# A change to a kernel

A Trainium2 kernel in Tile for eight cores. Each change is traced through the code before it is run; then its result is given, and at the end why.

## The reference

~~~python
import math
import jax, jax.numpy as jnp
from jax import lax
import numpy as np
D_MODEL = 1024
BATCH = 1
SEQ = 4096
DEPTH = 2
N_HEADS = 16
N_KV_HEADS = 4
HEAD_DIM = 64
GROUP = N_HEADS // N_KV_HEADS
ATTN_WIDTH = N_HEADS * HEAD_DIM
KV_WIDTH = N_KV_HEADS * HEAD_DIM
WINDOW = 128
BLOCK = 128
ATTN_IN = 2 * ATTN_WIDTH + 2 * KV_WIDTH
POOL_WIDTH = D_MODEL
POOL_WINDOWS = (2, 4, 8, 16)
N_POOL_GROUPS = len(POOL_WINDOWS)
POOL_GC = POOL_WIDTH // N_POOL_GROUPS
POOL_IN = 2 * POOL_WIDTH
N_MIXERS = 2
N_A = (DEPTH + 1) // 2
N_B = DEPTH // 2
EPS = 1e-6
kernel_name = "hybrid_swa_sink_multiscale_pool"
def rmsnorm(x, g):
    xf = x.astype(jnp.float32)
    y = xf * lax.rsqrt(jnp.mean(xf * xf, axis=-1, keepdims=True) + EPS)
    return (y * g.astype(jnp.float32)).astype(x.dtype)
def swa_with_sinks(q, k, v, sinks):
    B, S = q.shape[0], q.shape[1]
    nb = S // BLOCK
    qb = q.reshape(B, nb, BLOCK, N_KV_HEADS, GROUP, HEAD_DIM)
    def band(t):
        tb = t.reshape(B, nb, BLOCK, N_KV_HEADS, HEAD_DIM)
        prev = jnp.pad(tb, ((0, 0), (1, 0), (0, 0), (0, 0), (0, 0)))[:, :-1]
        return jnp.concatenate([prev, tb], axis=2)
    kc, vc = band(k), band(v)
    s = jnp.einsum('bnqhgd,bnkhd->bnhgqk', qb, kc).astype(jnp.float32)
    s = s * (1.0 / math.sqrt(HEAD_DIM))
    qi = jnp.arange(BLOCK)[:, None]
    kj = jnp.arange(2 * BLOCK)[None, :]
    diff = qi + BLOCK - kj
    in_band = (diff >= 0) & (diff < WINDOW)
    not_pad = (jnp.arange(nb)[:, None, None] > 0) | (kj[None] >= BLOCK)
    valid = in_band[None] & not_pad
    s = jnp.where(valid[None, :, None, None], s, -jnp.inf)
    sink = sinks.astype(jnp.float32).reshape(N_KV_HEADS, GROUP)[:, :, None, None]
    m = jnp.maximum(jnp.max(s, axis=-1, keepdims=True), sink)
    p = jnp.exp(s - m)
    denom = jnp.sum(p, axis=-1, keepdims=True) + jnp.exp(sink - m)
    p = (p / denom).astype(v.dtype)
    o = jnp.einsum('bnhgqk,bnkhd->bnqhgd', p, vc)
    return o.reshape(B, S, ATTN_WIDTH)
def attn_layer(h, w_in, sinks, w_out):
    B, S, _ = h.shape
    proj = h @ w_in
    q, k, v, z = jnp.split(proj, [ATTN_WIDTH, ATTN_WIDTH + KV_WIDTH, ATTN_WIDTH + 2 * KV_WIDTH], axis=-1)
    q = q.reshape(B, S, N_KV_HEADS, GROUP, HEAD_DIM)
    k = k.reshape(B, S, N_KV_HEADS, HEAD_DIM)
    v = v.reshape(B, S, N_KV_HEADS, HEAD_DIM)
    o = swa_with_sinks(q, k, v, sinks)
    return (o * jax.nn.silu(z)) @ w_out
def multiscale_pool(u):
    B, S, _ = u.shape
    uf = u.astype(jnp.float32).reshape(B, S, N_POOL_GROUPS, POOL_GC)
    cs = jnp.pad(jnp.cumsum(uf, axis=1), ((0, 0), (1, 0), (0, 0), (0, 0)))
    outs = []
    for gi, w in enumerate(POOL_WINDOWS):
        c = cs[:, :, gi]
        lower = jnp.pad(c[:, :S + 1 - w], ((0, 0), (w - 1, 0), (0, 0)))
        count = jnp.minimum(jnp.arange(1, S + 1), w).astype(jnp.float32)[None, :, None]
        outs.append((c[:, 1:] - lower) / count - uf[:, :, gi])
    return jnp.stack(outs, axis=2).astype(u.dtype)
def pool_layer(h, w_in, w_mix, scale, w_out):
    B, S, _ = h.shape
    u, z = jnp.split(h @ w_in, [POOL_WIDTH], axis=-1)
    p = multiscale_pool(u)
    m = jnp.einsum('bsgc,gcd->bsgd', p, w_mix).reshape(B, S, POOL_WIDTH) * scale
    return (m * jax.nn.silu(z)) @ w_out
def setup_float32(seed: int = 0) -> dict:
    key = jax.random.key(0)
    ks = jax.random.split(key, 12)
    out_scale = 1.0 / math.sqrt(2.0 * DEPTH)
    x = jax.random.normal(ks[0], (BATCH, SEQ, D_MODEL), jnp.float32)
    norm_g = 1.0 + 0.05 * jax.random.normal(ks[1], (DEPTH, D_MODEL), jnp.float32)
    attn_w_in = jax.random.normal(ks[2], (N_A, D_MODEL, ATTN_IN), jnp.float32) * D_MODEL ** -0.5
    attn_sinks = 0.5 * jax.random.normal(ks[3], (N_A, N_HEADS), jnp.float32)
    attn_w_out = jax.random.normal(ks[4], (N_A, ATTN_WIDTH, D_MODEL), jnp.float32) * ATTN_WIDTH ** -0.5 * out_scale
    pool_w_in = jax.random.normal(ks[5], (N_B, D_MODEL, POOL_IN), jnp.float32) * D_MODEL ** -0.5
    pool_w_mix = jax.random.normal(ks[6], (N_B, N_POOL_GROUPS, POOL_GC, POOL_GC), jnp.float32) * POOL_GC ** -0.5
    pool_scale = 1.0 + 0.1 * jax.random.normal(ks[7], (N_B, POOL_WIDTH), jnp.float32)
    pool_w_out = jax.random.normal(ks[8], (N_B, POOL_WIDTH, D_MODEL), jnp.float32) * POOL_WIDTH ** -0.5 * out_scale
    final_g = 1.0 + 0.05 * jax.random.normal(ks[9], (D_MODEL,), jnp.float32)
    return {"x": x, "norm_g": norm_g, "attn_w_in": attn_w_in, "attn_sinks": attn_sinks,
            "attn_w_out": attn_w_out, "pool_w_in": pool_w_in, "pool_w_mix": pool_w_mix,
            "pool_scale": pool_scale, "pool_w_out": pool_w_out, "final_g": final_g}
def reference_float32(x, norm_g, attn_w_in, attn_sinks, attn_w_out, pool_w_in, pool_w_mix,
              pool_scale, pool_w_out, final_g):
    for i in range(DEPTH):
        h = rmsnorm(x, norm_g[i])
        j = i // N_MIXERS
        if i % N_MIXERS == 0:
            y = attn_layer(h, attn_w_in[j], attn_sinks[j], attn_w_out[j])
        else:
            y = pool_layer(h, pool_w_in[j], pool_w_mix[j], pool_scale[j], pool_w_out[j])
        x = x + y.astype(x.dtype)
    return rmsnorm(x, final_g)
_drawn_inputs = setup_float32
def setup_float32(seed=0):
    import zlib
    import numpy as np
    out = dict(_drawn_inputs(seed))
    spreads = {}
    factors = {'norm_g': 2.839, 'attn_sinks': 31.392}
    for name, (base, spread) in spreads.items():
        noise = np.random.default_rng([zlib.crc32(name.encode()), seed]).standard_normal(out[name].shape)
        drawn = base * np.exp(spread * noise) if base else spread * noise
        out[name] = __import__('jax').numpy.asarray(drawn.astype(out[name].dtype))
    for name, factor in factors.items():
        out[name] = (out[name] * factor).astype(out[name].dtype)
    return out
def setup_inputs():
    return {k: jnp.asarray(v).astype(jnp.bfloat16) for k, v in setup_float32(0).items()}
def reference(**inputs):
    out = reference_float32(**{k: v.astype(jnp.float32) for k, v in inputs.items()})
    return jax.tree.map(lambda v: v.astype(jnp.bfloat16), out)
~~~

## The kernel

This version passes the check below.

~~~python
from contextlib import ExitStack
import ml_dtypes
import numpy as np
import concourse.bass as bass
from concourse import mybir
from concourse.libnrt import get_dma_mask_from_physical, logical_to_physical_core_id
BF = mybir.dt.bfloat16
F32 = mybir.dt.float32
U8 = mybir.dt.uint8
ALU = mybir.AluOpType
ACTF = mybir.ActivationFunctionType
AX = mybir.AxisListType
ENG = mybir.EngineType
EPS = 1e-6
NCORE = 8
TOK = 512
NB = 4
D = 1024
KT = 8
WINDOWS = (2, 4, 8, 16)
HALO = 16
PW = 130
def input_shard_spec():
    return {}
def _tables():
    bf = ml_dtypes.bfloat16
    ident = np.eye(128, dtype=np.float32).astype(bf)
    qi = np.arange(128)[:, None]
    kj = np.arange(128)[None, :]
    upper = (kj > qi).astype(np.uint8)
    neg = np.zeros((NCORE, 128, 128), np.float32)
    neg[0] = -1e28
    cur = np.zeros((128, 4, 128), np.float32)
    prev = np.zeros((128, 4, 128), np.float32)
    head = np.zeros((128, 4, 128), np.float32)
    t = np.arange(128)
    for g, w in enumerate(WINDOWS):
        lag = t[None, :] - t[:, None]
        inside = (lag >= 0) & (lag < w)
        eye = lag == 0
        cur[:, g] = inside / w - eye
        head[:, g] = inside / np.minimum(t + 1, w)[None, :] - eye
        prev[:, g] = (lag + 128 < w) / w
    band = 0.5 * np.stack([cur, prev], axis=1)
    first = np.broadcast_to(band[None], (NCORE, *band.shape)).copy()
    first[0, :, 0] = 0.5 * head
    first[0, :, 1] = 0.0
    return ident, upper, neg.astype(bf), band.astype(bf).reshape(128, -1), first.astype(bf).reshape(NCORE, 128, -1)
def _rank_of(arm):
    return arm.logical % NCORE
def _route(arm, rank):
    dst = logical_to_physical_core_id(arm.logical - arm.logical % NCORE + rank, arm.node_id_4)
    return dict(
        pid=dst % NCORE,
        routing_id=arm.pa.rid,
        dma_engine_mask=get_dma_mask_from_physical(arm.pa.phys, dst),
    )
def _arrivals(arm, src, dst):
    base = arm.logical - arm.logical % NCORE
    phys = [logical_to_physical_core_id(base + r, arm.node_id_4) for r in (src, dst)]
    return bin(get_dma_mask_from_physical(*phys)).count("1")
def kernel(tc, ins, outs):
    nc = tc.nc
    out = outs[0]
    ident_np, upper_np, neg_np, band_np, first_np = _tables()
    ident_d = nc.inline_tensor(ident_np, name="c_ident")
    upper_d = nc.inline_tensor(upper_np, name="c_upper")
    neg_d = nc.inline_tensor(neg_np, name="c_neg")
    band_d = nc.inline_tensor(band_np, name="c_band")
    first_d = nc.inline_tensor(first_np, name="c_first")
    pid = nc.sync.partition_id()
    x_blk = ins["x"].rearrange("o (n p) d -> n p (o d)", p=128)
    w_in = ins["attn_w_in"].rearrange("o (k p) n -> p (o k) n", p=128)
    w_out = ins["attn_w_out"].rearrange("o (k p) n -> p (o k) n", p=128)
    p_in = ins["pool_w_in"].rearrange("o (k p) n -> p (o k) n", p=128)
    p_rows = ins["pool_w_in"].rearrange("o (k p) n -> k p (o n)", p=128)[:, :, 0:D]
    p_mix = ins["pool_w_mix"].rearrange("o g (c p) d -> p (o g) c d", p=128)
    p_out = ins["pool_w_out"].rearrange("o (k p) n -> p (o k) n", p=128)
    out_v = out.rearrange("o (r b p) d -> p b r (o d)", r=NCORE, b=NB)
    top = ExitStack()
    wp = top.enter_context(tc.sbuf_pool(name="persist", bufs=1))
    ident = wp.tile([128, 128], BF, name="ident")
    upper = wp.tile([128, 128], U8, name="upper")
    neg = wp.tile([128, 128], BF, name="neg")
    ones = wp.tile([128, 128], BF, name="ones")
    band = wp.tile([128, 2, 4, 128], BF, name="band")
    first = wp.tile([128, 2, 4, 128], BF, name="first")
    gb = wp.tile([128, 3, D], BF, name="gb")
    sink_b = wp.tile([128, 16], BF, name="sink_b")
    sink_f = wp.tile([128, 4, 2, 2], F32, name="sink_f")
    nhalf = wp.tile([128, 1], F32, name="nhalf")
    x1 = wp.tile([128, NB, D], F32, name="x1")
    wz = wp.tile([128, KT, D], BF, name="wz")
    wum = wp.tile([128, KT, D], BF, name="wum")
    halo = wp.tile([128, D], BF, name="halo")
    stat = top.enter_context(tc.sbuf_pool(name="stat", bufs=4))
    junkp = top.enter_context(tc.sbuf_pool(name="junk", bufs=2))
    hp = top.enter_context(tc.sbuf_pool(name="hp", bufs=2))
    psA = top.enter_context(tc.psum_pool(name="psA", bufs=3))
    psT = top.enter_context(tc.psum_pool(name="psT", bufs=1))
    class Norm:
        def __init__(self, halves, g, dst, evac):
            self.halves, self.g, self.dst, self.evac = halves, g, dst, evac
            self.ss = stat.tile([128, 2], F32, name="ss")
            self.n = len(halves)
        def square(self, i):
            src = self.halves[i]
            junk = junkp.tile([128, D], BF, name="junk")
            nc.scalar.activation(junk[:, 0:src.shape[-1]], src, ACTF.Square, accum_out=self.ss[:, i:i + 1])
        def rstd(self):
            ss = self.ss[:, 0:1]
            if self.n == 2:
                sq = stat.tile([128, 1], F32, name="sq")
                nc.vector.tensor_tensor(sq[:], ss, self.ss[:, 1:2], ALU.add)
                ss = sq[:]
            ms = stat.tile([128, 1], F32, name="ms")
            nc.vector.tensor_scalar(ms[:], ss, 1.0 / D, EPS, ALU.mult, ALU.add)
            self.rs = stat.tile([128, 1], F32, name="rs")
            nc.gpsimd.tensor_tensor(self.rs[:], ms[:], nhalf[:], ALU.pow)
        def scale(self):
            self.h = hp.tile([128, D], BF, name="h")
            w = D // self.n
            for i, src in enumerate(self.halves):
                cols = slice(i * w, (i + 1) * w)
                nc.vector.scalar_tensor_tensor(self.h[:, cols], src, self.rs[:], self.g[:, cols], ALU.mult, ALU.mult)
        def transpose(self, pool=None):
            tr = (pool or psT).tile([128, KT, 128], BF, name="tr")
            for k in range(KT):
                nc.tensor.transpose(tr[:, k], self.h[:, k * 128:(k + 1) * 128], ident[:])
            self.evac(self.dst, tr[:])
    nc.gpsimd.memset(nhalf[:], -0.5)
    nc.gpsimd.memset(ones[:], 1.0)
    nc.gpsimd.memset(halo[:], 0.0)
    sched = tc.manual_schedule(engines={ENG.PE, ENG.DVE, ENG.Activation, ENG.Pool})
    sched.__enter__()
    l1 = ExitStack()
    ap = l1.enter_context(tc.sbuf_pool(name="l1", bufs=1))
    ahp = l1.enter_context(tc.sbuf_pool(name="l1h", bufs=2))
    x = ap.tile([128, NB + 1, D], BF, name="x")
    wo = ap.tile([128, KT, D], BF, name="wo")
    QT = ap.tile([128, KT, TOK], BF, name="QT")
    KTt = ap.tile([128, 4, TOK + 128], BF, name="KTt")
    V = ap.tile([128, NB + 1, 256], BF, name="V")
    gate = ap.tile([128, KT, TOK], BF, name="gate")
    GT = ap.tile([128, KT, TOK], BF, name="GT")
    l1w = ExitStack()
    app = l1w.enter_context(tc.sbuf_pool(name="l1w", bufs=1, side="right"))
    hT = app.tile([128, KT, TOK + 128], BF, name="hT")
    wi = app.tile([128, KT, 2560], BF, name="wi")
    wmix = app.tile([128, 4, 2, 256], BF, name="wmix")
    wus = app.tile([128, D], BF, name="wus")
    wusT = app.tile([128, KT, 128], BF, name="wusT")
    wfold = app.tile([128, D], BF, name="wfold")
    scl = app.tile([128, D], BF, name="scl")
    nc.scalar.dma_start(out=ident[:], in_=ident_d[:, :])
    nc.scalar.dma_start(out=upper[:], in_=upper_d[:, :])
    nc.scalar.dma_start(out=sink_b[:], in_=ins["attn_sinks"][0:1, :].broadcast_to([128, 16]))
    nc.scalar.dma_start(out=gb[:, 0], in_=ins["norm_g"][0:1, :].broadcast_to([128, D]))
    def load_x(p):
        src = pid * NB + (3 - p) if p < 4 else (pid * NB + 31) % 32
        nc.sync.dma_start(out=x[:, p], in_=x_blk[bass.ds(src, 1)].rearrange("n p d -> p (n d)"))
    load_x(0)
    load_x(1)
    nc.sync.dma_start(out=wi[:, :, 1280:1536], in_=w_in[:, :, 1280:1536])
    load_x(2)
    load_x(3)
    load_x(4)
    nc.sync.dma_start(out=neg[:], in_=neg_d[bass.ds(pid, 1)].rearrange("n p d -> p (n d)"))
    nc.sync.dma_start(out=wi[:, :, 1024:1280], in_=w_in[:, :, 1024:1280])
    nc.sync.dma_start(out=wi[:, :, 0:512], in_=w_in[:, :, 0:512])
    nc.sync.dma_start(out=wi[:, :, 512:1024], in_=w_in[:, :, 512:1024])
    nc.sync.dma_start(out=wus[:], in_=p_rows[bass.ds(pid, 1)].rearrange("k p n -> p (k n)"))
    nc.sync.dma_start(out=wmix[:], in_=p_mix)
    nc.sync.dma_start(out=scl[:], in_=ins["pool_scale"][0:1, :].broadcast_to([128, D]))
    nc.sync.dma_start(out=wi[:, :, 1536:2048], in_=w_in[:, :, 1536:2048])
    nc.sync.dma_start(out=wi[:, :, 2048:2560], in_=w_in[:, :, 2048:2560])
    nc.sync.dma_start(out=wo[:], in_=w_out)
    nc.sync.dma_start(out=gb[:, 1], in_=ins["norm_g"][1:2, :].broadcast_to([128, D]))
    nc.sync.dma_start(out=wz[:], in_=p_in[:, :, D:])
    nc.sync.dma_start(out=band[:].rearrange("p a g t -> p (a g t)"), in_=band_d[:, :])
    nc.sync.dma_start(out=first[:].rearrange("p a g t -> p (a g t)"), in_=first_d[bass.ds(pid, 1)].rearrange("n p d -> p (n d)"))
    nc.sync.dma_start(out=gb[:, 2], in_=ins["final_g"].rearrange("(o d) -> o d", o=1).broadcast_to([128, D]))
    def acc_tile():
        return psA.tile([128, 512], F32, name="acc")
    def vproj(p):
        acc = acc_tile()
        for k in range(KT):
            nc.tensor.matmul(acc[:, :256], lhsT=hT[:, k, p * 128:(p + 1) * 128], rhs=wi[:, k, 1280:1536], start=k == 0, stop=k == KT - 1)
        nc.vector.tensor_scalar(V[:, p], acc[:, :256], 0.5, None, ALU.mult)
    def kproj(psS, i):
        acc = psS.tile([128, 2, 2, 256], F32, name="S")[:].rearrange("p a b c -> p (a b c)")
        for lo, n in ((0, 512), (512, 128)):
            for k in range(KT):
                nc.tensor.matmul(acc[:, lo:lo + n], lhsT=wi[:, k, 1024 + i * 128:1024 + (i + 1) * 128], rhs=hT[:, k, lo:lo + n], start=k == 0, stop=k == KT - 1)
        for s in range(2):
            r = slice(s * 64, (s + 1) * 64)
            nc.scalar.copy(KTt[0:64, 2 * i + s], acc[r, 0:640])
            nc.vector.tensor_copy(KTt[64:128, 2 * i + s], acc[r, 0:640])
    def qproj(t):
        acc = acc_tile()
        for k in range(KT):
            nc.tensor.matmul(acc[:], lhsT=wi[:, k, t * 128:(t + 1) * 128], rhs=hT[:, k, 0:TOK], start=k == 0, stop=k == KT - 1)
        nc.scalar.mul(QT[:, t], acc[:], 0.125)
    def zproj(kv, half):
        acc = acc_tile()
        cols = slice(half * 256, (half + 1) * 256)
        for j in range(2):
            c = 1536 + (2 * kv + j) * 128
            for k in range(KT):
                nc.tensor.matmul(acc[:, j * 256:(j + 1) * 256], lhsT=wi[:, k, c:c + 128], rhs=hT[:, k, cols], start=k == 0, stop=k == KT - 1)
        th = junkp.tile([128, 512], F32, name="th")
        nc.scalar.activation(th[:], acc[:], ACTF.Tanh, scale=0.5)
        nc.vector.scalar_tensor_tensor(gate[:, 2 * kv:2 * kv + 2, cols], th[:].rearrange("p (j t) -> p j t", j=2), 1.0, acc[:].rearrange("p (j t) -> p j t", j=2), ALU.add, ALU.mult)
    upper_b = upper[:].unsqueeze(1).broadcast_to([128, 4, 128])
    class Unit:
        def __init__(self, n):
            self.n, self.p, self.kv = n, n // 4, n % 4
        def scores(self):
            p, kv = self.p, self.kv
            S = psS.tile([128, 2, 2, 256], F32, name="S")
            for j in range(2):
                for s in range(2):
                    r = slice(s * 64, (s + 1) * 64)
                    q = QT[r, 2 * kv + j, p * 128:(p + 1) * 128]
                    if p == 3:
                        nc.tensor.matmul(S[:, s, j, 128:256], lhsT=ones[r], rhs=neg[r], start=True, stop=False)
                        nc.tensor.matmul(S[:, s, j, 128:256], lhsT=q, rhs=KTt[r, kv, 512:640], start=False, stop=True)
                        nc.tensor.matmul(S[:, s, j, 0:128], lhsT=q, rhs=KTt[r, kv, 384:512], start=True, stop=True)
                    else:
                        nc.tensor.matmul(S[:, s, j], lhsT=q, rhs=KTt[r, kv, p * 128:p * 128 + 256], start=True, stop=True)
            self.S = S[:].rearrange("p s j k -> p (s j) k")
            nc.vector.copy_predicated(self.S[:, :, 0:128], upper_b, self.S[:, :, 128:256])
            nc.vector.tensor_copy(self.S[:, :, 128:129], sink_f[:, kv].rearrange("p s j -> p (s j)").unsqueeze(2))
            self.nm = stat.tile([128, 4], F32, name="nm")
            nc.vector.tensor_reduce(self.nm[:], self.S[:, :, 0:129], AX.X, ALU.max, negate=True)
        def exp(self):
            self.den = stat.tile([128, 4], F32, name="den")
            self.P = ahp.tile([128, 4, PW], BF, name="P")
            for h in range(4):
                nc.scalar.activation(self.P[:, h, 0:129], self.S[:, h, 0:129], ACTF.Exp, bias=self.nm[:, h:h + 1], accum_out=self.den[:, h:h + 1])
        def normalise(self):
            rc = stat.tile([128, 4], F32, name="rc")
            nc.vector.reciprocal(rc[:], self.den[:])
            nc.gpsimd.tensor_tensor(self.P[:, :, 0:128], self.P[:, :, 0:128], rc[:].unsqueeze(2).broadcast_to([128, 4, 128]), ALU.mult)
        def transpose(self):
            tr = psT.tile([128, KT, 128], BF, name="tr")
            for h in range(4):
                nc.tensor.transpose(tr[:, h], self.P[:, h, 0:128], ident[:])
            PT = ahp.tile([128, 4, 128], BF, name="PT")
            nc.scalar.copy(PT[:], tr[:, 0:4])
            self.Pc = ahp.tile([128, 4, 128], BF, name="Pc")
            self.Pp = ahp.tile([128, 4, 128], BF, name="Pp")
            nc.gpsimd.affine_select(self.Pp[:], PT[:], [[0, 4], [-1, 128]], ALU.is_gt, 0.0, base=0, channel_multiplier=1)
            nc.gpsimd.affine_select(self.Pc[:], PT[:], [[0, 4], [1, 128]], ALU.is_ge, 0.0, base=0, channel_multiplier=-1)
        def values(self):
            p, kv = self.p, self.kv
            O = acc_tile()
            for prev in (True, False):
                for s in range(2):
                    r = slice(s * 64, (s + 1) * 64)
                    rhs = (self.Pp if prev else self.Pc)[:, 2 * s:2 * s + 2]
                    nc.tensor.matmul(O[r, 0:256], lhsT=V[:, p + 1 if prev else p, kv * 64:(kv + 1) * 64], rhs=rhs, start=prev, stop=not prev)
            cols = slice(p * 128, (p + 1) * 128)
            nc.vector.tensor_tensor(GT[:, 2 * kv:2 * kv + 2, cols], O[:, 0:256].rearrange("p (j q) -> p j q", j=2), gate[:, 2 * kv:2 * kv + 2, cols], ALU.mult)
    def outproj(p, n):
        acc = acc_tile()
        for t in range(8):
            nc.tensor.matmul(acc[:], lhsT=GT[:, t, p * 128:(p + 1) * 128], rhs=wo[:, t, n * 512:(n + 1) * 512], start=t == 0, stop=t == 7)
        nc.vector.tensor_tensor(x1[:, 3 - p, n * 512:(n + 1) * 512], acc[:], x[:, p, n * 512:(n + 1) * 512], ALU.add)
    evac_act = lambda dst, src: nc.scalar.copy(dst, src)
    evac_dve = lambda dst, src: nc.vector.tensor_copy(dst, src)
    ps0_cm = ExitStack()
    ps0 = ps0_cm.enter_context(tc.psum_pool(name="ps0", bufs=3, reuse_waits="tile"))
    norms = [Norm([x[:, p]], gb[:, 0], hT[:, :, p * 128:(p + 1) * 128], evac_act if p % 2 else evac_dve) for p in range(NB + 1)]
    norms[0].square(0)
    norms[0].rstd()
    norms[1].square(0)
    norms[0].scale()
    norms[1].rstd()
    norms[0].transpose(ps0)
    for p in range(1, NB + 1):
        if p + 1 < NB + 1:
            norms[p + 1].square(0)
        norms[p].scale()
        if p + 1 < NB + 1:
            norms[p + 1].rstd()
        norms[p].transpose(ps0)
        vproj(p - 1)
    vproj(4)
    ps0_cm.close()
    psS_cm = ExitStack()
    psS = psS_cm.enter_context(tc.psum_pool(name="psS", bufs=2, reuse_waits="tile"))
    kproj(psS, 0)
    kproj(psS, 1)
    nc.vector.tensor_copy(sink_f[:].rearrange("p kv s j -> p kv j s"), sink_b[:].rearrange("p (kv j s) -> p kv j s", kv=4, j=2))
    l2 = ExitStack()
    st = {}
    def open_l2():
        l1w.close()
        bp = l2.enter_context(tc.sbuf_pool(name="l2a", bufs=1, side="right", reuse_waits="tile"))
        st["h2T"] = bp.tile([128, KT, TOK], BF, name="h2T")
        st["gate2"] = bp.tile([128, KT, TOK], BF, name="gate2")
        st["wpout"] = bp.tile([128, KT, D], BF, name="wpout")
        nc.sync.dma_start(out=st["wpout"][:], in_=p_out)
        st["v"] = bp.tile([128, NB, D], BF, name="v")
    def fold_transposes():
        tr = psT.tile([128, KT, 128], BF, name="tr")
        for c in range(KT):
            nc.tensor.transpose(tr[:, c], wus[:, c * 128:(c + 1) * 128], ident[:])
        nc.scalar.copy(wusT[:], tr[:])
    def fold():
        for half in range(2):
            acc = acc_tile()
            for gg in range(2):
                g = 2 * half + gg
                for c in range(2):
                    nc.tensor.matmul(acc[:, gg * 256:(gg + 1) * 256], lhsT=wusT[:, 2 * g + c], rhs=wmix[:, g, c], start=c == 0, stop=c == 1)
            cols = slice(half * 512, (half + 1) * 512)
            nc.vector.tensor_tensor(wfold[:, cols], acc[:], scl[:, cols], ALU.mult)
    def gather_fold():
        with tc.collective(replica_groups=[list(range(NCORE))], shared_outs=[wum[:]], sems=1) as cc:
            inc = cc.remote_dma_broadcast_einops(wum[:], wfold[:], remote_sem=cc.sems[0], repeat="R p f -> S p R f")
            cc.wait_inc(cc.sems[0], inc, acquire=[wum[:]])
    def vproj2(b, n):
        acc = acc_tile()
        for k in range(KT):
            nc.tensor.matmul(acc[:], lhsT=st["h2T"][:, k, b * 128:(b + 1) * 128], rhs=wum[:, k, n * 512:(n + 1) * 512], start=k == 0, stop=k == KT - 1)
        nc.scalar.copy(st["v"][:, b, n * 512:(n + 1) * 512], acc[:])
    def zproj2(b, half):
        acc = acc_tile()
        toks = slice(b * 128, (b + 1) * 128)
        for j in range(4):
            c = (4 * half + j) * 128
            for k in range(KT):
                nc.tensor.matmul(acc[:, j * 128:(j + 1) * 128], lhsT=wz[:, k, c:c + 128], rhs=st["h2T"][:, k, toks], start=k == 0, stop=k == KT - 1)
        th = junkp.tile([128, 512], F32, name="th")
        nc.scalar.activation(th[:], acc[:], ACTF.Tanh, scale=0.5)
        nc.vector.scalar_tensor_tensor(st["gate2"][:, 4 * half:4 * half + 4, toks], th[:].rearrange("p (j t) -> p j t", j=4), 1.0, acc[:].rearrange("p (j t) -> p j t", j=4), ALU.add, ALU.mult)
    def exchange():
        v = st["v"]
        with tc.collective(replica_groups=[list(range(NCORE))], shared_outs=[halo[:]], sems=1) as cc:
            for arm in tc.SwitchCoreId([ENG.Pool]):
                rank = _rank_of(arm)
                cc.remote_dma(halo[128 - HALO:128], v[128 - HALO:128, 3], remote_sem=cc.sems[0], **_route(arm, (rank + 1) % NCORE))
                cc.wait_inc(cc.sems[0], _arrivals(arm, (rank + 7) % NCORE, rank), acquire=[halo[:]])
    n2 = {}
    def out_block(p, n):
        b = 3 - p
        outproj(p, n)
        if n == 0:
            n2[b] = Norm([x1[:, b, 0:512], x1[:, b, 512:D]], gb[:, 1], None, evac_act)
        n2[b].square(n)
    def h2_transpose(b):
        n2[b].dst = st["h2T"][:, :, b * 128:(b + 1) * 128]
        n2[b].transpose()
    units = [Unit(n) for n in range(16)]
    plan = {
        0: [(qproj, 6), (qproj, 7), (zproj, 0, 0)],
        1: [(zproj, 1, 0)],
        2: [(zproj, 2, 0), (fold_transposes,)],
        3: [(zproj, 3, 0), (fold,)],
        4: [(gather_fold,), (zproj, 0, 1)],
        5: [(out_block, 0, 0), (out_block, 0, 1)],
        6: [(zproj, 1, 1), (lambda: n2[3].rstd(),)],
        7: [(zproj, 2, 1), (lambda: n2[3].scale(),)],
        8: [(zproj, 3, 1), (open_l2,), (h2_transpose, 3)],
        9: [(vproj2, 3, 0), (out_block, 1, 0)],
        10: [(vproj2, 3, 1), (out_block, 1, 1)],
        11: [(exchange,), (zproj2, 3, 0), (lambda: n2[2].rstd(),)],
        12: [(zproj2, 3, 1), (lambda: n2[2].scale(),)],
        13: [(h2_transpose, 2), (vproj2, 2, 0), (out_block, 2, 0)],
        14: [(vproj2, 2, 1), (out_block, 2, 1)],
        15: [(zproj2, 2, 0), (lambda: n2[1].rstd(),)],
        16: [(zproj2, 2, 1), (lambda: n2[1].scale(),)],
    }
    for t in range(2):
        qproj(t)
    units[0].scores()
    units[0].exp()
    for t in range(2, 4):
        qproj(t)
    units[0].normalise()
    units[1].scores()
    units[1].exp()
    for t in range(4, 6):
        qproj(t)
    for n in range(17):
        if n + 1 < 16:
            units[n + 1].normalise()
        if n + 2 < 16:
            units[n + 2].scores()
        if n < 16:
            units[n].transpose()
        if n + 2 < 16:
            units[n + 2].exp()
        if n:
            units[n - 1].values()
        for step, *args in plan[n]:
            step(*args)
    psS_cm.close()
    psB = l2.enter_context(tc.psum_pool(name="psB", bufs=4, reuse_waits="tile"))
    def acc_tile():
        return psB.tile([128, 512], F32, name="accb")
    out_block(3, 0)
    out_block(3, 1)
    l1.close()
    cp = l2.enter_context(tc.sbuf_pool(name="l2b", bufs=1, reuse_waits="tile"))
    gate2, h2T, v, wpout = st["gate2"], st["h2T"], st["v"], st["wpout"]
    y = cp.tile([128, NB, D], BF, name="y")
    recv = cp.tile([128, NB, NCORE - 1, D], BF, name="recv")
    def mix(b):
        table = band if b else first
        before = v[:, b - 1] if b else halo[:]
        for half in range(2):
            acc = acc_tile()
            for j in range(4):
                c = 4 * half + j
                cols = slice(c * 128, (c + 1) * 128)
                nc.tensor.matmul(acc[:, j * 128:(j + 1) * 128], lhsT=before[:, cols], rhs=table[:, 1, c // 2], start=True, stop=False)
                nc.tensor.matmul(acc[:, j * 128:(j + 1) * 128], lhsT=v[:, b, cols], rhs=table[:, 0, c // 2], start=False, stop=True)
            part = slice(4 * half, 4 * half + 4)
            toks = slice(b * 128, (b + 1) * 128)
            nc.vector.tensor_tensor(h2T[:, part, toks], acc[:].rearrange("p (j t) -> p j t", j=4), gate2[:, part, toks], ALU.mult)
    n3 = {}
    def final(b):
        n3[b] = Norm([x1[:, b, 0:512], x1[:, b, 512:D]], gb[:, 2], None, None)
        for n in range(2):
            acc = acc_tile()
            cols = slice(n * 512, (n + 1) * 512)
            for k in range(KT):
                nc.tensor.matmul(acc[:], lhsT=h2T[:, k, b * 128:(b + 1) * 128], rhs=wpout[:, k, cols], start=k == 0, stop=k == KT - 1)
            nc.vector.tensor_tensor(x1[:, b, cols], acc[:], x1[:, b, cols], ALU.add)
            n3[b].square(n)
    def result(b):
        for n in range(2):
            cols = slice(n * 512, (n + 1) * 512)
            nc.vector.scalar_tensor_tensor(y[:, b, cols], x1[:, b, cols], n3[b].rs[:], gb[:, 2, cols], ALU.mult, ALU.mult)
    with tc.collective(replica_groups=[list(range(NCORE))], shared_outs=[recv[:]], sems=5, stream="ship") as cc:
        def ship(b, parts=1):
            n = D // parts
            for arm in tc.SwitchCoreId([ENG.Pool, ENG.SP]):
                rank = _rank_of(arm)
                for h in range(parts):
                    cols = slice(h * n, (h + 1) * n)
                    sem = cc.sems[b if parts == 1 or h == 0 else NB]
                    if rank:
                        cc.remote_dma(recv[:, b, rank - 1, cols], y[:, b, cols], remote_sem=sem, **_route(arm, 0))
                    else:
                        if b == 3:
                            cc.wait_entry_barrier(synchronizes=[recv[:]])
                        cc.wait_inc(sem, sum(_arrivals(arm, r, 0) for r in range(1, NCORE)), acquire=[recv[:, b, :, cols]])
                        nc.sync.dma_start(out=out_v[:, b, 0, cols], in_=y[:, b, cols])
                        nc.sync.dma_start(out=out_v[:, b, 1:NCORE, cols], in_=recv[:, b, :, cols])
        h2_transpose(1)
        mix(3)
        vproj2(1, 0)
        n2[0].rstd()
        vproj2(1, 1)
        n2[0].scale()
        final(3)
        mix(2)
        n3[3].rstd()
        h2_transpose(0)
        result(3)
        ship(3)
        vproj2(0, 0)
        vproj2(0, 1)
        final(2)
        zproj2(1, 0)
        n3[2].rstd()
        zproj2(1, 1)
        result(2)
        ship(2)
        mix(1)
        zproj2(0, 0)
        final(1)
        zproj2(0, 1)
        n3[1].rstd()
        mix(0)
        result(1)
        ship(1)
        final(0)
        n3[0].rstd()
        result(0)
        ship(0, 2)
    sched.__exit__(None, None, None)
    l2.close()
    top.close()
~~~

## The check

Each version is built for the chip and then run in the instruction-level simulator with its race detector on. The run must end, and the outputs must be finite and agree with the reference within bounds. A version can fail by a data race, a semaphore race, a deadlock, NaN or inf, wrong values, a read of memory that it has not written, or a refusal by the build. The simulator fills memory that was never written with NaN and refuses most reads of bytes that still belong to an earlier tile. Tile gives a tile its slot at its first write; tiles of one tag take their slots in the order in which the code first writes them, while other ready work may be reordered; a deadlock over slots is found when the kernel is built.

## Change 1, to the kernel above

~~~diff
--- before.py
+++ after.py
@@ -106,15 +106,11 @@
         def square(self, i):
             src = self.halves[i]
             junk = junkp.tile([128, D], BF, name="junk")
-            nc.scalar.activation(junk[:, 0:src.shape[-1]], src, ACTF.Square, accum_out=self.ss[:, i:i + 1])
+            nc.scalar.activation(junk[:, 0:src.shape[-1]], src, ACTF.Square, scale=D ** -0.5, accum_out=self.ss[:, i:i + 1])
         def rstd(self):
-            ss = self.ss[:, 0:1]
-            if self.n == 2:
-                sq = stat.tile([128, 1], F32, name="sq")
-                nc.vector.tensor_tensor(sq[:], ss, self.ss[:, 1:2], ALU.add)
-                ss = sq[:]
             ms = stat.tile([128, 1], F32, name="ms")
-            nc.vector.tensor_scalar(ms[:], ss, 1.0 / D, EPS, ALU.mult, ALU.add)
+            other = self.ss[:, 1:2] if self.n == 2 else 0.0
+            nc.gpsimd.tensor_scalar(ms[:], self.ss[:, 0:1], other, EPS, ALU.add, ALU.add)
             self.rs = stat.tile([128, 1], F32, name="rs")
             nc.gpsimd.tensor_tensor(self.rs[:], ms[:], nhalf[:], ALU.pow)
         def scale(self):
@@ -123,11 +119,12 @@
             for i, src in enumerate(self.halves):
                 cols = slice(i * w, (i + 1) * w)
                 nc.vector.scalar_tensor_tensor(self.h[:, cols], src, self.rs[:], self.g[:, cols], ALU.mult, ALU.mult)
-        def transpose(self, pool=None):
-            tr = (pool or psT).tile([128, KT, 128], BF, name="tr")
+        def transpose(self, tr):
+            self.tr = tr
             for k in range(KT):
                 nc.tensor.transpose(tr[:, k], self.h[:, k * 128:(k + 1) * 128], ident[:])
-            self.evac(self.dst, tr[:])
+        def evacuate(self):
+            self.evac(self.dst, self.tr)
     nc.gpsimd.memset(nhalf[:], -0.5)
     nc.gpsimd.memset(ones[:], 1.0)
     nc.gpsimd.memset(halo[:], 0.0)
@@ -182,6 +179,8 @@
     nc.sync.dma_start(out=gb[:, 2], in_=ins["final_g"].rearrange("(o d) -> o d", o=1).broadcast_to([128, D]))
     def acc_tile():
         return psA.tile([128, 512], F32, name="acc")
+    def tr_tile():
+        return acc_tile()[:].bitcast(BF).rearrange("p (k t) -> p k t", k=KT)
     def vproj(p):
         acc = acc_tile()
         for k in range(KT):
@@ -212,6 +211,7 @@
         nc.scalar.activation(th[:], acc[:], ACTF.Tanh, scale=0.5)
         nc.vector.scalar_tensor_tensor(gate[:, 2 * kv:2 * kv + 2, cols], th[:].rearrange("p (j t) -> p j t", j=2), 1.0, acc[:].rearrange("p (j t) -> p j t", j=2), ALU.add, ALU.mult)
     upper_b = upper[:].unsqueeze(1).broadcast_to([128, 4, 128])
+    trs = psT.tile([128, 2, 4, 128], BF, name="trs")
     class Unit:
         def __init__(self, n):
             self.n, self.p, self.kv = n, n // 4, n % 4
@@ -243,11 +243,11 @@
             nc.vector.reciprocal(rc[:], self.den[:])
             nc.gpsimd.tensor_tensor(self.P[:, :, 0:128], self.P[:, :, 0:128], rc[:].unsqueeze(2).broadcast_to([128, 4, 128]), ALU.mult)
         def transpose(self):
-            tr = psT.tile([128, KT, 128], BF, name="tr")
+            tr = trs[:, self.n % 2]
             for h in range(4):
                 nc.tensor.transpose(tr[:, h], self.P[:, h, 0:128], ident[:])
             PT = ahp.tile([128, 4, 128], BF, name="PT")
-            nc.scalar.copy(PT[:], tr[:, 0:4])
+            nc.scalar.copy(PT[:], tr)
             self.Pc = ahp.tile([128, 4, 128], BF, name="Pc")
             self.Pp = ahp.tile([128, 4, 128], BF, name="Pp")
             nc.gpsimd.affine_select(self.Pp[:], PT[:], [[0, 4], [-1, 128]], ALU.is_gt, 0.0, base=0, channel_multiplier=1)
@@ -272,20 +272,23 @@
     ps0_cm = ExitStack()
     ps0 = ps0_cm.enter_context(tc.psum_pool(name="ps0", bufs=3, reuse_waits="tile"))
     norms = [Norm([x[:, p]], gb[:, 0], hT[:, :, p * 128:(p + 1) * 128], evac_act if p % 2 else evac_dve) for p in range(NB + 1)]
+    def ps0_tile():
+        return ps0.tile([128, KT, 128], BF, name="tr0")[:]
     norms[0].square(0)
     norms[0].rstd()
+    norms[0].scale()
     norms[1].square(0)
-    norms[0].scale()
     norms[1].rstd()
-    norms[0].transpose(ps0)
-    for p in range(1, NB + 1):
+    for p in range(NB + 1):
+        norms[p].transpose(ps0_tile())
         if p + 1 < NB + 1:
-            norms[p + 1].square(0)
-        norms[p].scale()
-        if p + 1 < NB + 1:
-            norms[p + 1].rstd()
-        norms[p].transpose(ps0)
-        vproj(p - 1)
+            norms[p + 1].scale()
+        norms[p].evacuate()
+        if p + 2 < NB + 1:
+            norms[p + 2].square(0)
+            norms[p + 2].rstd()
+        if p:
+            vproj(p - 1)
     vproj(4)
     ps0_cm.close()
     psS_cm = ExitStack()
@@ -304,10 +307,10 @@
         nc.sync.dma_start(out=st["wpout"][:], in_=p_out)
         st["v"] = bp.tile([128, NB, D], BF, name="v")
     def fold_transposes():
-        tr = psT.tile([128, KT, 128], BF, name="tr")
+        tr = tr_tile()
         for c in range(KT):
             nc.tensor.transpose(tr[:, c], wus[:, c * 128:(c + 1) * 128], ident[:])
-        nc.scalar.copy(wusT[:], tr[:])
+        nc.vector.tensor_copy(wusT[:], tr)
     def fold():
         for half in range(2):
             acc = acc_tile()
@@ -348,41 +351,42 @@
         b = 3 - p
         outproj(p, n)
         if n == 0:
-            n2[b] = Norm([x1[:, b, 0:512], x1[:, b, 512:D]], gb[:, 1], None, evac_act)
+            n2[b] = Norm([x1[:, b, 0:512], x1[:, b, 512:D]], gb[:, 1], None, evac_dve)
         n2[b].square(n)
     def h2_transpose(b):
         n2[b].dst = st["h2T"][:, :, b * 128:(b + 1) * 128]
-        n2[b].transpose()
+        n2[b].transpose(tr_tile())
+        n2[b].evacuate()
     units = [Unit(n) for n in range(16)]
     plan = {
-        0: [(qproj, 6), (qproj, 7), (zproj, 0, 0)],
+        0: [(qproj, 7), (zproj, 0, 0)],
         1: [(zproj, 1, 0)],
         2: [(zproj, 2, 0), (fold_transposes,)],
         3: [(zproj, 3, 0), (fold,)],
         4: [(gather_fold,), (zproj, 0, 1)],
         5: [(out_block, 0, 0), (out_block, 0, 1)],
-        6: [(zproj, 1, 1), (lambda: n2[3].rstd(),)],
-        7: [(zproj, 2, 1), (lambda: n2[3].scale(),)],
+        6: [(lambda: n2[3].rstd(),), (zproj, 1, 1), (lambda: n2[3].scale(),)],
+        7: [(zproj, 2, 1)],
         8: [(zproj, 3, 1), (open_l2,), (h2_transpose, 3)],
         9: [(vproj2, 3, 0), (out_block, 1, 0)],
-        10: [(vproj2, 3, 1), (out_block, 1, 1)],
-        11: [(exchange,), (zproj2, 3, 0), (lambda: n2[2].rstd(),)],
-        12: [(zproj2, 3, 1), (lambda: n2[2].scale(),)],
-        13: [(h2_transpose, 2), (vproj2, 2, 0), (out_block, 2, 0)],
-        14: [(vproj2, 2, 1), (out_block, 2, 1)],
-        15: [(zproj2, 2, 0), (lambda: n2[1].rstd(),)],
-        16: [(zproj2, 2, 1), (lambda: n2[1].scale(),)],
+        10: [(vproj2, 3, 1), (out_block, 1, 1), (lambda: n2[2].rstd(),)],
+        11: [(exchange,), (lambda: n2[2].scale(),), (zproj2, 3, 0)],
+        12: [(zproj2, 3, 1), (h2_transpose, 2)],
+        13: [(vproj2, 2, 0), (out_block, 2, 0)],
+        14: [(vproj2, 2, 1), (out_block, 2, 1), (lambda: n2[1].rstd(),)],
+        15: [(lambda: n2[1].scale(),), (zproj2, 2, 0)],
+        16: [(zproj2, 2, 1), (h2_transpose, 1)],
     }
-    for t in range(2):
+    for t in range(3):
         qproj(t)
     units[0].scores()
     units[0].exp()
-    for t in range(2, 4):
+    for t in range(3, 5):
         qproj(t)
     units[0].normalise()
     units[1].scores()
     units[1].exp()
-    for t in range(4, 6):
+    for t in range(5, 7):
         qproj(t)
     for n in range(17):
         if n + 1 < 16:
@@ -408,10 +412,10 @@
     gate2, h2T, v, wpout = st["gate2"], st["h2T"], st["v"], st["wpout"]
     y = cp.tile([128, NB, D], BF, name="y")
     recv = cp.tile([128, NB, NCORE - 1, D], BF, name="recv")
-    def mix(b):
+    def mix(b, halves=(0, 1)):
         table = band if b else first
         before = v[:, b - 1] if b else halo[:]
-        for half in range(2):
+        for half in halves:
             acc = acc_tile()
             for j in range(4):
                 c = 4 * half + j
@@ -424,12 +428,15 @@
     n3 = {}
     def final(b):
         n3[b] = Norm([x1[:, b, 0:512], x1[:, b, 512:D]], gb[:, 2], None, None)
+        accs = [acc_tile(), acc_tile()]
+        for part in range(2):
+            for n in range(2):
+                cols = slice(n * 512, (n + 1) * 512)
+                for k in range(4 * part, 4 * part + 4):
+                    nc.tensor.matmul(accs[n][:], lhsT=h2T[:, k, b * 128:(b + 1) * 128], rhs=wpout[:, k, cols], start=k == 0, stop=k == KT - 1)
         for n in range(2):
-            acc = acc_tile()
             cols = slice(n * 512, (n + 1) * 512)
-            for k in range(KT):
-                nc.tensor.matmul(acc[:], lhsT=h2T[:, k, b * 128:(b + 1) * 128], rhs=wpout[:, k, cols], start=k == 0, stop=k == KT - 1)
-            nc.vector.tensor_tensor(x1[:, b, cols], acc[:], x1[:, b, cols], ALU.add)
+            nc.vector.tensor_tensor(x1[:, b, cols], accs[n][:], x1[:, b, cols], ALU.add)
             n3[b].square(n)
     def result(b):
         for n in range(2):
@@ -451,19 +458,18 @@
                         cc.wait_inc(sem, sum(_arrivals(arm, r, 0) for r in range(1, NCORE)), acquire=[recv[:, b, :, cols]])
                         nc.sync.dma_start(out=out_v[:, b, 0, cols], in_=y[:, b, cols])
                         nc.sync.dma_start(out=out_v[:, b, 1:NCORE, cols], in_=recv[:, b, :, cols])
-        h2_transpose(1)
         mix(3)
+        n2[0].rstd()
         vproj2(1, 0)
-        n2[0].rstd()
+        n2[0].scale()
         vproj2(1, 1)
-        n2[0].scale()
+        h2_transpose(0)
         final(3)
         mix(2)
         n3[3].rstd()
-        h2_transpose(0)
+        vproj2(0, 0)
         result(3)
         ship(3)
-        vproj2(0, 0)
         vproj2(0, 1)
         final(2)
         zproj2(1, 0)
@@ -471,14 +477,16 @@
         zproj2(1, 1)
         result(2)
         ship(2)
-        mix(1)
+        mix(1, [0])
         zproj2(0, 0)
+        mix(1, [1])
         final(1)
+        mix(0, [0])
+        n3[1].rstd()
         zproj2(0, 1)
-        n3[1].rstd()
-        mix(0)
         result(1)
         ship(1)
+        mix(0, [1])
         final(0)
         n3[0].rstd()
         result(0)
~~~

### Trace

1. The hunks, in order.
- `square` gains `scale=D ** -0.5`.
- `rstd` drops the tag `sq` and the two Vector instructions, and forms `ms` with one `nc.gpsimd.tensor_scalar`.
- `Norm.transpose` takes a tile; `evacuate` is split off.
- `tr_tile` makes a bf16 view of an `acc` bank.
- `trs`, one `psT` tile of two halves, replaces the units' `tr`.
- The first-layer loop is reordered, on tag `tr0`.
- `fold_transposes` and `h2_transpose` use `tr_tile` and evacuate on Vector.
- `plan` shifts `qproj`, `rstd`, `scale` and `h2_transpose`.
- `mix` takes `halves`; `final` interleaves two accumulators.
- The tail inside the `ship` collective is reordered.

2. `square` and `rstd`. `D ** -0.5` is 1/32, so the squares are x²/1024 and their sum is the mean. Then `ms = ss + other + EPS`, with `other` either 0.0 or `self.ss[:, 1:2]`, a [128,1] F32 SBUF operand. All operands lie in SBUF, so GpSimd meets no PSUM. For n = 1 column 1 of `ss` is unwritten, and `other` is then 0.0, so it is not read. The mean is unchanged.

3. Tag `ss` has 4 slots and five first-layer norms. Writes run square(0), square(1), square(2) at p=0, square(3) at p=1, square(4) at p=2. The fifth needs `norms[0].ss`, last read by `norms[0].rstd()` ahead of the loop. Tag `rs` is last read by `scale` one trip after it is written. Tag `h` has 2 slots: transpose(p) reads h(p) before scale(p+2) writes. No slot cycle appears.

4. The first loop. At p=0: transpose(0), scale(1), evacuate(0), square(2), rstd(2), with no vproj. At p=2: transpose(2), scale(3), evacuate(2), square(4), rstd(4), vproj(1). At p=4: transpose(4), evacuate(4), vproj(3); then vproj(4) after the loop. Each `scale(p+1)` follows its `rstd`, and each vproj follows its evacuation. `tr0` holds three banks of 2048 bytes, as `tr` did in `ps0`.

5. `trs` is 2·4·128·2 = 2048 bytes, one bank. Can the PE write half 1 while ScalarE copies half 0? That would be a bank collision. The two accesses are to one tensor and one bank, and Tile orders same-bank accesses of two engines within a tensor, so transpose n+1 waits for `nc.scalar.copy(PT[:], tr)` of unit n. Each half is written in full before it is read. Banks: psA 3 + psT 1 + psS 2·2 = 8.

6. `tr_tile`: [128,512] F32 seen as bf16 is 1024 columns, split 8 × 128; input and output of the transpose are both bf16, at unit step with even runs. `tr_tile` looks up `acc_tile` when called, so after the redefinition it draws from psB. Each such tile is evacuated before the next tile of its tag in program order. The printed lines do not include the definition of `bitcast`; nothing in them speaks against this use.

7. `plan` and the prelude. qproj(0..2) precede units[0].scores (QT 0,1); 3,4 precede units[1] (QT 2,3); 5,6 precede units[2] (QT 4,5) at n=0; qproj(7) in plan[0] precedes units[3].scores at n=1. `n2[2].rstd` follows `out_block(1,1)` at 10, its scale is at 11 and its transpose at 12; `vproj2(2,0)` is at 13. For b=1: rstd 14, scale 15, transpose 16, after `out_block(2,1)`. `exchange` at 11 still follows both `vproj2(3,·)`. Every read here has its writer earlier.

8. `final`: `accs[0]` and `accs[1]` are separate banks of psB (4 slots). The order is k=0..3 into each, then k=4..7 into each, with `start` at k=0 and `stop` at k=7. The `first_mm` clear covers one bank, so the Trainium skill's PSUM rule on groups open in one bank is not touched. The adds follow immediately.

9. The tail, block 1. `mix(1, [0])` writes `h2T[:, 0:4, 128:256]`. Readers of those bytes as normalised activations are `vproj2(1,·)` and `zproj2(1,·)`, both already issued. `zproj2(0, 0)` in between reads only `toks` 0:128. Then `mix(1, [1])` writes parts 4:8, and `final(1)` reads all 8. This order is sound.

10. The tail, block 0. The new order is `final(1)`, `mix(0, [0])`, `n3[1].rstd()`, `zproj2(0, 1)`, …, `mix(0, [1])`, `final(0)`. Does `mix(0, [0])` overwrite something `zproj2(0, 1)` still needs? `mix` ends in `nc.vector.tensor_tensor(h2T[:, part, toks], ...)` with part 0:4 and toks 0:128. `h2T` is `st["h2T"]`, the same tile. `zproj2(0, 1)` runs `for k in range(KT)` with `rhs=st["h2T"][:, k, toks]`, so k=0..3 at columns 0:128 are exactly the bytes just overwritten.

11. Could scheduling hide this? The tracked dependence runs from the earlier writer in the code to the later reader, so the matmul waits for the overwrite and reads finite gated values where normalised input is required. No race arises, and no NaN. `gate2[:, 4:8, 0:128]` is therefore computed from four wrong k-tiles of eight. `mix(0, [1])` multiplies by it, and `final(0)` feeds k=4..7 into the output.

12. The extent: each core's block 0 is 128 of 512 tokens, a quarter of all rows. Half the contraction of half the gate channels holds unrelated data, which goes into `x1[:, 0]` through `wpout` and then into all 1024 output columns. `norm_g` is scaled by 2.839, so the gate is far from negligible; rounding bounds would not cover it.

13. `ship` and the semaphores: the order 3, 2, 1, 0 and the waits are untouched, and `result(b)` follows `n3[b].rstd()` in each case.

14. Forecast: the construct certain on every schedule is `mix(0, [0])` placed ahead of `zproj2(0, 1)`. The build and the run should finish, and the outputs should be finite but wrong in block 0 of every core. The shared `trs` bank and the bitcast view are the next riskiest, and neither shows a fault.

Verdict before the run: it gives wrong values (chance of passing: 3 in 100).

### Result

The version gave wrong values.

~~~text
AssertionError: relative error 3.168751e-01 > 2e-2
assert 0.3168751251455933 < 0.02
~~~

## Trying a fix

Step 10 found the fault: `mix(0, [0])` overwrites `h2T` before `zproj2(0, 1)` reads it. The relative error 3.168751e-01 against the bound 2e-2 is finite wrong output, as steps 11 and 12 describe. The repair here puts that read first; `mix(1, ...)` already follows both of its readers.

~~~diff
--- before.py
+++ after.py
@@ -482,7 +482,7 @@
         mix(1, [1])
         final(1)
-        mix(0, [0])
         n3[1].rstd()
         zproj2(0, 1)
+        mix(0, [0])
         result(1)
         ship(1)
~~~

Both `vproj2(0, ...)` and both `zproj2(0, ...)` calls now read block 0 of `h2T` before either half of `mix(0, ...)` writes it, and `final(0)` still follows both halves. No tile is added, and `mix(0, [0])` takes and frees its `accb` slots in order. The remaining risk is a second numerical fault hidden by the first, in the bitcast view or the new `rstd`; neither shows one, and both already built and ran. Chance of passing: 93 in 100.

The patched version passed the check.

The pass confirms the cause. The patch cures the fault: both halves of `mix(0, …)` now follow every reader of block 0's old contents, and nothing beyond that order is added. It gives up one placement of the change, `mix(0, [0])` ahead of `n3[1].rstd()` and `zproj2(0, 1)`; the split of `mix` and all other hunks stay, none of them tested alone. The patched version was not run on a chip.

## Why change 1 failed

The rule is that of Tile's dependence tracking: a later read gets the last value written before it in program order, and Tile keeps that order, so a misplaced write gives no race. Before the change the same overwrite of `h2T` was safe, because both calls each of `vproj2(0, …)` and `zproj2(0, …)` came before `mix(0)`. A chip would compute the same wrong gate (not run).

The trace in hindsight. Step 10 decided it, by matching the overwritten bytes with the matmul's reads; steps 11 and 12 carried this to the output, and all three hold.

Recounted: the banks are 3 + 1 + 4 = 8, `trs` is 2048 bytes, five norms rotate through four `ss` slots, and `qproj` runs three, two and two times, then once for t = 7.

Step 6 rested on the unprinted `bitcast`. The patched version keeps `tr_tile`, `trs`, the Pool `tensor_scalar` and the interleaved `final`, so the doubts about them are settled for the build and the simulator; on a chip they are not run. The places that step 14 ranked next are unchanged in it.

To carry over. When a change splits or moves a step that writes its result over bytes whose old contents are read elsewhere, or moves one of those reads, list every reader of the old contents and check that each still comes before the first piece that overwrites what it reads.
